# A change to a kernel

A Trainium2 kernel in Tile. Each change is traced through the code before it is run; then its result is given, and at the end why.

## The inputs

From the reference program:

~~~python
D_MODEL = 1024
BATCH = 1
SEQ = 512
DEPTH = 2
A_HEADS = 4
A_DK = 128
A_DV = 128
A_KD = A_HEADS * A_DK
A_WIDTH = A_HEADS * A_DV
A_CHUNK = 64
B_Q_HEADS = 8
B_KV_HEADS = 2
B_HEAD_DIM = 64
B_WIDTH = B_Q_HEADS * B_HEAD_DIM
B_KV_WIDTH = B_KV_HEADS * B_HEAD_DIM
WINDOW = 128
ROPE_DIM = B_HEAD_DIM // 4
ROPE_THETA = 500000.0
AB_IN_WIDTH = 2 * A_KD + 2 * A_WIDTH + B_WIDTH + 2 * B_KV_WIDTH
AB_OUT_WIDTH = A_WIDTH + B_WIDTH
POOL_WINDOWS = (2, 4, 8, 16)
POOL_GROUPS = 4
POOL_GROUP = D_MODEL // POOL_GROUPS
D_FF = 2816
CONV_WIDTH = 3
N_EVEN = (DEPTH + 1) // 2
N_ODD = DEPTH // 2
ALPHA = (2.0 * DEPTH) ** 0.25
BETA = (8.0 * DEPTH) ** -0.25
LN_EPS = 1e-5
RMS_EPS = 1e-6
F32 = jnp.float32
CTX_LEN = 256
GRID_W = 64
N_EVEN_2 = (DEPTH + 1) // 2
N_ODD_2 = DEPTH // 2
N_MOD = 6
EPS = 1e-6
MIX_WIDTH = D_MODEL
FOURIER_WIDTH = MIX_WIDTH // 2
FOURIER_GROUPS = 4
FOURIER_GROUP_DIM = FOURIER_WIDTH // FOURIER_GROUPS
GLA_HEADS = 4
GLA_DV = GLA_VAL_WIDTH // GLA_HEADS
def setup_inputs(seed=0):
    out = dict(first_inputs(seed))
    for name, value in second_inputs(seed + 1).items():
        if name != "x":
            out[name + "_2"] = value
    return out
def setup_inputs(seed=0):
    import zlib
    import numpy as np
    out = dict(_drawn_inputs(seed))
    spreads = {}
    factors = {'hgrn_norm_g': 8.0,
     'attn_sinks': 8.0,
     'pool_scale': 8.0,
     'ffn_conv_b': 8.0,
     'g_norm_mix_2': 3.739,
     'g_norm_ffn_2': 3.175,
     'g_norm_final_2': 2.723,
     'g_gla_out_2': 7.183,
     'g_q_2': 8.0,
     'g_k_2': 8.0,
     'b_ffn_conv_2': 3.739}
    for name, (base, spread) in spreads.items():
        noise = np.random.default_rng([zlib.crc32(name.encode()), seed]).standard_normal(out[name].shape)
        drawn = base * np.exp(spread * noise) if base else spread * noise
        out[name] = __import__('jax').numpy.asarray(drawn.astype(out[name].dtype))
    for name, factor in factors.items():
        out[name] = (out[name] * factor).astype(out[name].dtype)
    return out
~~~

## The kernel

This version passes the check below. Parts that the changes do not touch are left out, as marked.

~~~python
# ... lines 1 to 4 stand in the diff
import concourse.tile as tile
from concourse import mybir
F32 = mybir.dt.float32
F32R = mybir.dt.float32r
I32 = mybir.dt.int32
U8 = mybir.dt.uint8
AF = mybir.ActivationFunctionType
ALU = mybir.AluOpType
PSUM = bass.MemoryType.PSUM
P = 128
D = 1024
KD = 8
T = 512
TC = 256
# ... lines 19 to 21 left out
LN_EPS = 1e-5
EPS = 1e-6
# ... lines 24 to 36 left out
def constants():
# ... lines 38 to 49 left out
    sw = np.zeros((P, 256), np.float32)
# ... lines 51 to 79 left out
    rs = np.ones((P, T), np.float32)
# ... lines 81 to 89 left out
def layout(inp):
# ... lines 91 to 127 left out
    a["g_q"] = vec_layout(g("g_q_2"))[:, 0].copy()
    a["g_k"] = vec_layout(g("g_k_2"))[:, 0].copy()
# ... lines 130 to 136 left out
    return {k: np.ascontiguousarray(v) for k, v in a.items()}
DEBUG = dict(h0a=(128,8,512),oa=(128,4,512),ob=(128,4,512),h0b=(128,8,512),h1b=(128,8,512))
# ... lines 139 to 145 stand in the diff
        self.nc = tc.nc
        self.A = A
        self.n = 0
    def nm(self, s):
        self.n += 1
        return f"{s}_{self.n}"
    def pool(self, es, name, bufs=1, **kw):
        return es.enter_context(self.tc.tile_pool(name=name, bufs=bufs, **kw))
    def t(self, pool, shape, tag, dt=F32, bufs=None):
# ... lines 155 to 161 stand in the diff
        lh, ll = l
        rh, rl = r
        self.mm(out, lh, rh, start, False)
        self.mm(out, lh, rl, False, False)
        self.mm(out, ll, rh, False, stop)
    def mark(self, s):
        MARKS.append((int(self.nc.get_next_instruction_name().split("-")[1]), s))
# ... lines 169 to 176 left out
    def load_mask(self, name, pool=None):
        r = self.raw(self.A[name].rearrange("p a b -> p (a b)"), 1024)
        t = self.t(pool or self.cp, [P, 8, P], "c_" + name, U8)
        self.nc.vector.tensor_copy(t.rearrange("p a b -> p (a b)"), r[:, :1024])
        return t
    def setup(self, es):
        nc = self.nc
        self.cp = self.pool(es, "cp")
        self.wp = self.pool(es, "wp")
        self.xp = self.pool(es, "xp")
# ... lines 187 to 201 stand in the diff
        for _ in range(n):
            while self.fillers:
                try:
                    next(self.fillers[0])
                    break
                except StopIteration:
                    self.fillers.pop(0)
    def drain(self):
        while self.fillers:
            self.tick()
    def raw(self, src, n=2048):
        t = self.t(self.wp, [P, 2048], "raw", bufs=NRAW)
# ... lines 214 to 221 left out
    def piece(self, src, nk=KD):
        r = self.raw(src, nk * 256)[:, :nk * 256].rearrange("p (k c) -> p k c", c=256)
        return lambda j: self.split2(r[:, :, j * P:(j + 1) * P], nk)
# ... lines 225 to 231 left out
    def mod_third(self, M, pad, w, bias, ncol, g):
        nc = self.nc
        acc = self.ps()
        for k in range(KD):
            r = self.raw(w[k * P:(k + 1) * P, g * 2048:(g + 1) * 2048])
            with self.tc.high_priority():
                for q in range(4):
                    self.mm(acc[32 * q:32 * q + 32, :], pad[:, k, :], r[:, q * 512:(q + 1) * 512],
                            k == 0, k == KD - 1, skip_group_check=True, tile_position=(0, 32 * q))
            if k < KD - 1:
                yield
        row = self.nt()
        nc.vector.tensor_copy(row, acc)
        tp = self.ps((P, 4, P))
        for b in range(4):
            nc.tensor.transpose(tp[:, b, :], row[:, b * P:(b + 1) * P], self.ident)
        for i in range(ncol):
            o = M[:, i, g * 16:(g + 1) * 16].rearrange("p (q b) -> p b q", b=4)
            nc.vector.tensor_tensor(out=o, in0=tp[:, :, i::32],
                                    in1=bias[:, g * 16:(g + 1) * 16].rearrange("p (q b) -> p b q", b=4), op=ALU.add)
# ... lines 252 to 320 stand in the diff
                nc.vector.scalar_tensor_tensor(out=t, in0=X[:, k, c0:c0 + n], scalar=A[:, k:k + 1], in1=rs,
                                               op0=ALU.mult, op1=ALU.mult)
            self.finish(oh[:, k, c0:c0 + n], ol[:, k, c0:c0 + n], t, B[:, k:k + 1])
    def finish(self, oh, ol, t, b):
        nc = self.nc
        nc.scalar.activation(oh, t, AF.Identity, bias=b)
        nc.vector.scalar_tensor_tensor(out=ol, in0=t, scalar=b, in1=oh.bitcast(F32), op0=ALU.add, op1=ALU.subtract)
    def split(self, oh, ol, src):
        self.nc.scalar.copy(oh, src)
# ... lines 330 to 335 stand in the diff
            nc.gpsimd.tensor_scalar(out=x, in0=x, scalar1=A[:, k:k + 1], scalar2=B[:, k:k + 1], op0=ALU.mult, op1=ALU.add)
    def hpair(self, n=T):
        return (self.t(self.xp, [P, KD, n], "hH", F32R), self.t(self.xp, [P, KD, n], "hL", F32R))
    def proj(self, ps, w, h, nk=KD):
        for k in range(nk):
            self.mm3(ps, [x[:, k, :] for x in w], [x(k) if callable(x) else x[:, k, :] for x in h], k == 0, k == nk - 1)
    def projT(self, w, h, c0=0, n=T, nk=KD):
        ps = self.ps((P, n))
        self.proj(ps, w, [x[:, :, c0:c0 + n] for x in h], nk)
        return ps
    def pieceK(self, src):
        r = self.raw(src)[:, :].rearrange("p (k c) -> p k c", c=256)
        return [self.split2(r[:, 4 * j:4 * j + 4, :], 4, 256) for j in range(2)]
    def projN(self, src, hs, put):
        ws = self.pieceK(src)
        n = len(hs)
        pss = [self.ps((P, 256)) for _ in range(n)]
        for j in range(2):
            for c in range(n):
                o = pss[c]
                for k in range(4):
                    l, r = [x[:, 4 * j + k, :] for x in hs[c]], [x[:, k, :] for x in ws[j]]
                    st, sp = j == 0 and k == 0, j == 1 and k == 3
                    self.mm3(o, l, r, st, sp)
        for i, ps in enumerate(pss):
            put(i, ps)
    def add_out(self, X, d, c0, n, ps, gv):
# ... lines 363 to 395 stand in the diff
        gmax = max(b - a for a, b in groups)
        with ExitStack() as es:
            gp = self.pool(es, self.nm("ffn"), reuse_waits="tile")
            def finish(f, g, f0, o, n, pu, pv):
                t = gate(gp, f, pu, pv, n)
                self.split(g[0][:, f - f0, o:o + n], g[1][:, f - f0, o:o + n], t)
            def up_group(f0, f1, first):
                g = (self.t(gp, [P, gmax, tot], "gH", F32R, bufs=2), self.t(gp, [P, gmax, tot], "gL", F32R, bufs=2))
                f = f0
                if first:
# ... lines 406 to 408 left out
                    for i in range(nf2):
                        pc = self.piece(up[f0 + i])
# ... lines 411 to 423 left out
                for f in range(f, f1):
                    pc = self.piece(up[f])
# ... lines 426 to 434 left out
            def down_group(f0, f1, g):
                nf = f1 - f0
                for c in range(4):
                    pc = self.piece(dn[c, :, f0:f1, :], nf)
# ... lines 439 to 447 left out
            def last_down(gs):
                f0, f1 = gs[0][0], gs[-1][1]
                nf = f1 - f0
                per = 8 // nf
                ws = []
                for c in range(4):
                    r = self.raw(dn[c, :, f0:f1, :], nf * 256)[:, :nf * 256].rearrange("p (k c) -> p k c", c=256)
                    ws.append(r)
                H = {}
                for d0 in range(0, KD, per):
                    h = self.t(self.wp, [P, 1024], "wh", F32R, bufs=NW)
                    l = self.t(self.wp, [P, 1024], "wl", F32R, bufs=NW)
                    for d in range(d0, d0 + per):
                        o = (d - d0) * nf * P
                        vw = [x[:, o:o + nf * P].rearrange("p (k c) -> p k c", c=P) for x in (h, l)]
                        r = ws[d // 2][:, :, (d % 2) * P:(d % 2 + 1) * P]
                        nc.scalar.copy(vw[0], r)
                        nc.vector.tensor_tensor(out=vw[1], in0=r, in1=vw[0].bitcast(F32), op=ALU.subtract)
                        H[d] = vw
                fs = [(g, f) for a, b, g in gs for f in range(b - a)]
                o = 0
# ... lines 469 to 482 stand in the diff
            for i, (f0, f1) in enumerate(groups):
                g = up_group(f0, f1, i == 0)
# ... lines 485 to 496 stand in the diff
                                               in1=t[:, sh:], op0=ALU.mult, op1=ALU.add)
            nc.scalar.activation(t, t, AF.Silu)
            nc.vector.tensor_tensor(out=t, in0=t, in1=pv, op=ALU.mult)
            return t
        return gate
    def gate2(self, l):
        nc = self.nc
        cw, cb = self.cw2, self.cb2
        def conv(t, ps, f, n):
            nc.scalar.activation(t, ps, AF.Identity, scale=cw[:, l, 1, f:f + 1], bias=cb[:, l, f:f + 1])
            nc.vector.scalar_tensor_tensor(out=t[:, 1:], in0=ps[:, :n - 1], scalar=cw[:, l, 0, f:f + 1],
                                           in1=t[:, 1:], op0=ALU.mult, op1=ALU.add)
# ... lines 509 to 516 stand in the diff
            nc.vector.tensor_tensor(out=t, in0=t, in1=u, op=ALU.mult)
            return t
        return gate
    def head_out(self, dst, o, g, sil, n):
# ... lines 521 to 532 stand in the diff
    def rope_tables(self, C, S):
        nc = self.nc
        pi = self.t(self.np, [P, T], "nt", I32, bufs=NT)
        nc.sync.dma_start(pi, self.A["pos"].rearrange("(o t) -> o t", o=1).broadcast_to([P, T]))
        a, k = self.nt(), self.nt()
# ... lines 538 to 541 left out
        nc.vector.tensor_scalar(out=k, in0=k, scalar1=magic, scalar2=None, op0=ALU.add)
        nc.vector.tensor_scalar(out=k, in0=k, scalar1=-magic, scalar2=None, op0=ALU.add)
# ... lines 544 to 551 left out
        nc.scalar.activation(C, a, AF.Sin, scale=0.5)
# ... lines 553 to 567 left out
    def even1(self, h, X, gv, kind, st):
        nc = self.nc
        A = self.A
        win = A["w_in"]
        sl = lambda j: slice(j * T, (j + 1) * T)
        with ExitStack() as es:
            self.mark("hgrnP")
            ep = self.pool(es, "hgrn", reuse_waits="tile")
# ... lines 576 to 585 left out
            def gates(pr):
# ... lines 587 to 589 left out
                pc = self.piece(win[2 + pr])
                for j in range(2):
# ... lines 592 to 595 left out
                    nc.scalar.activation(k, ps, AF.Sigmoid, scale=-1.0)
                    nc.vector.tensor_scalar(out=f, in0=f, scalar1=om[:, hd:hd + 1], scalar2=lb[:, hd:hd + 1],
                                            op0=ALU.mult, op1=ALU.add)
                    nc.vector.tensor_scalar(out=k, in0=k, scalar1=om[:, hd:hd + 1], scalar2=None, op0=ALU.mult)
                pc = self.piece(win[pr])
                for j in range(2):
                    nc.scalar.copy(q[pr][:, sl(j)], self.projT(pc(j), h))
                self.tick(2)
            gates(0)
            for j in range(2):
                self.projN(win[4 + j], [[x[:, :, c * P:(c + 1) * P] for x in h] for c in range(4)],
# ... lines 607 to 613 stand in the diff
                    nc.scalar.activation(sag[:, pr * 2 + j, :], self.projT(pc(j), h), AF.Silu)
                self.tick()
# ... lines 616 to 628 stand in the diff
            cat = lambda k: [x[:, k % 4, :] for x in (catA, catB)[k // 4]]
            yield from self.outproj(A["w_out"], cat, X, gv, T, kind, st)
    def hgrn_head(self, cp, hd, PI, kk, q, v, sil, dst):
        nc = self.nc
        n = T
        att = self.t(cp, [P, 4, P], "att")
        SE = self.t(cp, [P, n], "SE")
        Qs = [self.t(cp, [P, n], f"lvQ{i}") for i in range(2)]
        Ks = [self.t(cp, [P, n], f"lvK{i}") for i in range(2)]
# ... lines 638 to 674 left out
        for c in range(3):
            sp = self.ps((P, P))
            self.mm(sp, kn[:, c, :], vs(c), True, True)
            S = self.t(cp, [P, P], f"S{c}")
# ... lines 679 to 690 left out
    def swa_inputs(self, h, es):
        nc = self.nc
        win = self.A["w_in"]
        self.mark("swaP")
        sp = self.pool(es, "swa", reuse_waits="tile")
        C, S = self.t(sp, [P, T], "C"), self.t(sp, [P, T], "S")
        self.rope_tables(C, S)
        qr = self.t(sp, [P, 4, T], "qr")
        kr = self.t(sp, [P, T], "kr")
        kp = [[self.t(sp, [P, T], f"kp{a}{b}") for b in range(2)] for a in range(2)]
        vd = self.t(sp, [P, 4, 2, 2, 64], "vd")
        def rope(dst, ps):
            x = self.nt()
            nc.scalar.copy(x, ps)
            rot = self.ps()
            self.mm(rot, self.perm, x, True, True)
            y = self.nt()
            nc.vector.tensor_tensor(out=y, in0=S, in1=rot, op=ALU.mult)
            nc.gpsimd.tensor_tensor(out=x, in0=x, in1=C, op=ALU.mult)
            nc.vector.tensor_tensor(out=dst, in0=x, in1=y, op=ALU.add)
        pc = self.piece(win[10])
        rope(kr, self.projT(pc(0), h))
        vT = self.nt()
        nc.scalar.copy(vT, self.projT(pc(1), h))
        for a in range(2):
            for b in range(2):
                nc.gpsimd.memset(kp[a][b][64 * (1 - b):64 * (1 - b) + 64, :], 0.0)
                nc.scalar.copy(kp[a][b][64 * b:64 * b + 64, :], kr[64 * a:64 * a + 64, :])
        vt = self.ps((P, 4, P))
        for c in range(4):
            nc.tensor.transpose(vt[:, c, :], vT[:, c * P:(c + 1) * P], self.ident)
        for b in range(2):
            nc.scalar.copy(vd[:, :, :, b, :], vt.rearrange("p c (k d) -> p c k d", k=2))
        for j2 in range(2):
            pc = self.piece(win[8 + j2])
            for j in range(2):
                rope(qr[:, j2 * 2 + j, :], self.projT(pc(j), h))
            self.tick(2)
        return sp, qr, kp, vd
    def swa(self, sw, catB, es):
        nc = self.nc
        sp, qr, kp, vd = sw
        for blk in range(4):
            lo = 0 if blk else P
            nk = 2 if blk else 1
            nm = self.t(sp, [P, 8], "nm", bufs=2)
# ... lines 737 to 774 left out
    def first_block(self, X):
        nc = self.nc
        A = self.A
# ... lines 778 to 782 left out
        self.ident = self.t(self.cp0, [P, P], "ident")
        nc.sync.dma_start(self.ident, A["k_ident"])
        self.mark("mod0")
        for _ in third(0, 0):
# ... lines 787 to 807 left out
        self.apply(h, X, 0, T, A0, m(0, 0), None)
        for k in range(KD):
# ... lines 810 to 812 left out
        st = {}
        vec = None
        for c0 in self.even1(h, X, m(0, 2), "ln", st):
            if c0 == 0:
                self.drain()
                self.mark("ln0a")
# ... lines 819 to 825 stand in the diff
        self.fillers += [third(1, 0), third(1, 1), third(1, 2)]
# ... lines 827 to 843 stand in the diff
            raw = self.raw(A["pool_w"].rearrange("p a b c -> p (a b c)")).rearrange("p (g k c) -> p g k c", g=4, k=2)
            W = [self.split2(raw[:, 2 * i:2 * i + 2].rearrange("p g k c -> p (g k) c"), 4, 256) for i in range(2)]
            for i, c0 in enumerate((0, 256)):
                for k in range(KD):
# ... lines 848 to 850 left out
                    nc.vector.scalar_tensor_tensor(out=x, in0=X[:, k, c0:c0 + 256], scalar=a[:, k:k + 1], in1=rss[i],
                                                   op0=ALU.mult, op1=ALU.mult)
                    nc.scalar.activation(x, x, AF.Identity, bias=b[:, k:k + 1])
# ... lines 854 to 856 left out
                    eng = nc.gpsimd if g == 3 else nc.vector
# ... lines 858 to 866 left out
                    nc.vector.scalar_tensor_tensor(out=cur, in0=cur, scalar=1.0 / w, in1=x, op0=ALU.mult, op1=ALU.subtract)
                    self.split(cat[0][:, k, c0:c0 + 256], cat[1][:, k, c0:c0 + 256], cur)
                self.ln_residual(X, c0, 256, ga, ba, rss[i])
                for d in range(KD):
                    g, j = d // 2, d % 2
                    ps = self.ps((P, 256))
                    for k in range(2):
# ... lines 874 to 880 stand in the diff
                self.ln_mid(h, X, c0, vec, st)
        self.dump("h1b", h[0].bitcast(F32))
        self.mark("ffn1_1")
# ... lines 884 to 899 stand in the diff
        A = self.A
        nch = n // P
        win = A["w_ei"]
        with ExitStack() as es:
            self.mark(f"e2P{n}")
            gp = self.pool(es, self.nm("even2"), reuse_waits="tile")
            zr = self.t(gp, [P, KD, 16], "zr")
            nc.sync.dma_start(zr, A["w_ez"])
            zH = self.t(self.wp, [P, 1024], "wh", F32R, bufs=NW).rearrange("p (k c) -> p k c", c=P)
            zL = self.t(self.wp, [P, 1024], "wl", F32R, bufs=NW).rearrange("p (k c) -> p k c", c=P)
# ... lines 910 to 919 left out
            pc = self.piece(win[2])
            for j in range(2):
                nc.scalar.mul(q[:, j, :], self.projT(pc(j), h, 0, n), 0.125)
            pc = self.piece(win[3])
# ... lines 924 to 930 left out
            for p2 in range(2):
                pc = self.piece(win[p2])
# ... lines 933 to 942 left out
            for pr in range(2):
                pc = self.piece(win[6 + pr])
# ... lines 945 to 947 left out
            cat = [self.cat_tile("hL", n), self.cat_tile("hH", n)]
# ... lines 949 to 973 left out
    def gla_pair(self, es0, pr, q, k_, v, zT, sr, cat, n, states, last):
        nc = self.nc
        nch = n // P
        tt = nc.vector.tensor_tensor
        ch = lambda x: x.rearrange("p (c t) -> p c t", t=P)
        with ExitStack() as es:
            gp = self.pool(es, self.nm("gla"), reuse_waits="tile")
# ... lines 981 to 1001 left out
            cs, cb = cum
# ... lines 1003 to 1047 left out
            for d in range(2):
# ... lines 1049 to 1065 left out
                S = None if states is None else states[pr][d]
                Sl = {}
                order = range(nch) if d == 0 else range(nch - 1, -1, -1)
                for i, c in enumerate(order):
# ... lines 1070 to 1078 left out
                    for hh in range(2):
                        s_ = slice(64 * hh, 64 * hh + 64)
                        src = ps[s_, hh * P:(hh + 1) * P]
# ... lines 1082 to 1086 left out
                    S = S2
                Ss.append(Sl)
                fin.append(S)
            for hh in range(2):
                hd = pr * 2 + hh
                op = self.ps((P, nch, P))
                for c in range(nch):
                    terms = [(v[:, c, hd * P:(hd + 1) * P], att[:, c, hh, :])]
                    for d in range(2):
                        if Ss[d][c] is not None:
                            terms.append((Ss[d][c], Qp[d][:, hh, c * P:(c + 1) * P]))
                    for i, (l_, r_) in enumerate(terms):
                        self.mm(op[:, c, :], l_, r_, i == 0, i == len(terms) - 1)
                self.head_out((cat[0][:, hd, :], cat[1][:, hd, :]), op.rearrange("p c t -> p (c t)"),
                              self.g_gla[:, hd:hd + 1], sr[:, hd, :], n)
        return fin
    def qk(self, dst, ps, g, n, C=None, S=None):
# ... lines 1104 to 1117 stand in the diff
        nc.vector.tensor_tensor(out=dst, in0=x, in1=y, op=ALU.add)
    def attention(self, h, hc, X, gv, st):
        nc = self.nc
        A = self.A
        wq = A["w_qkv"]
        NK = TC + T
        with ExitStack() as es:
            self.mark("attnP")
            ap = self.pool(es, "attn", reuse_waits="tile")
# ... lines 1127 to 1134 stand in the diff
            for j in range(2):
                w = pc(j)
                self.qk(kT[:, j, TC:], self.projT(w, h), self.g_k, T, C, S)
                self.qk(kT[:, j, :TC], self.projT(w, hc, 0, TC), self.g_k, TC)
            hs = [[x[:, :, c * P:(c + 1) * P] for x in hc] for c in range(2)] + \
                [[x[:, :, c * P:(c + 1) * P] for x in h] for c in range(4)]
            self.projN(wq[5], hs, lambda c, ps: nc.scalar.copy(v[:, c, :], ps))
            for p2 in range(4):
                pc = self.piece(wq[p2])
                for j in range(2):
                    self.qk(q[:, p2 * 2 + j, :], self.projT(pc(j), h), self.g_q, T, C, S)
# ... lines 1146 to 1152 stand in the diff
                Ps = self.t(sp, [P, 4, NK], "P", bufs=2)
                mx = self.t(sp, [P, 4, 2], "mx", bufs=2)
                sm = self.t(sp, [P, 4, 2], "sm", bufs=2)
                for b in range(4):
                    pss = []
                    for i in range(2):
                        ps = self.ps((P, 384))
                        self.mm(ps, q[:, hd, b * P:(b + 1) * P], kT[:, g, i * 384:(i + 1) * 384], True, True)
                        nc.vector.reduce_max(mx[:, b, i:i + 1], ps, axis=mybir.AxisListType.X)
                        pss.append(ps)
                    nc.vector.tensor_tensor(out=mx[:, b, 0:1], in0=mx[:, b, 0:1], in1=mx[:, b, 1:2], op=ALU.max)
                    nc.vector.tensor_scalar(out=mx[:, b, 0:1], in0=mx[:, b, 0:1], scalar1=-sc, scalar2=None, op0=ALU.mult)
                    for i in range(2):
                        nc.scalar.activation(Ps[:, b, i * 384:(i + 1) * 384], pss[i], AF.Exp, scale=sc,
                                             bias=mx[:, b, 0:1], accum_out=sm[:, b, i:i + 1])
                    nc.vector.tensor_tensor(out=sm[:, b, 0:1], in0=sm[:, b, 0:1], in1=sm[:, b, 1:2], op=ALU.add)
# ... lines 1169 to 1172 left out
                for kb in range(6):
                    tp = self.ps((P, 4, P))
                    for b in range(4):
                        nc.tensor.transpose(tp[:, b, :], Ps[:, b, kb * P:(kb + 1) * P], self.ident)
                    pt = self.nt()
                    nc.scalar.copy(pt, tp.rearrange("p b q -> p (b q)"))
# ... lines 1179 to 1184 stand in the diff
        nc = self.nc
        A = self.A
        for n in ("k_fd", "k_reset", "cw2", "cb2", "g_mix", "g_ffn", "g_fin", "b_gate", "g_gla", "g_q", "g_k"):
            setattr(self, n.removeprefix("k_"), self.load(n))
        self.bmask = self.load_mask("k_bmask")
        self.wgate = self.t(self.cp, [P, 2, 256], "wgate")
# ... lines 1191 to 1194 left out
        self.M2 = [self.t(self.cp, [P, 2, 48], f"M2_{l}") for l in range(2)]
        self.Xc = self.t(self.cp, [P, KD, TC], "Xc")
        nc.sync.dma_start(self.Xc, A["ctxT"])
        return lambda l, g: self.mod_third(self.M2[l], pad, A["mod2"][l], m2b[:, l], 2, g)
    def second_block(self, X):
        nc = self.nc
        A = self.A
        self.drain()
        M = self.M2
        Xc = self.Xc
        m = lambda l, c, i: M[l][:, c, i * KD:(i + 1) * KD]
        def av(g, l, c, i):
            o = self.v("A2")
            nc.vector.scalar_tensor_tensor(out=o, in0=m(l, c, i), scalar=1.0, in1=g, op0=ALU.add, op1=ALU.mult)
# ... lines 1209 to 1223 stand in the diff
        for c0, _ in self.even2(h, X, m(0, 0, 2), T, states, True, "rms", st):
            if c0 == 0:
                self.mark("n21")
                h = self.hpair()
            self.rms(h, X, c0, ax, m(0, 0, 3), st)
# ... lines 1229 to 1235 stand in the diff
            self.mark("ffn2_0")
            h2 = hc2 = None
            for Xs, c0 in self.ffn(A["up2_0"], A["dn2_0"], [(h, X, m(0, 0, 5), T), (hc, Xc, m(0, 1, 5), TC)], gr,
                                   self.gate2(0), "rms", st):
                if Xs is X:
                    if h2 is None:
                        self.drain()
                        ax = av(self.g_mix[:, 1], 1, 0, 1)
                        ac = av(self.g_mix[:, 1], 1, 1, 1)
                        h2 = self.hpair()
                    self.rms(h2, X, c0, ax, m(1, 0, 0), st[id(X)])
                else:
                    hc2 = (self.t(p, [P, KD, TC], "hcH", F32R), self.t(p, [P, KD, TC], "hcL", F32R))
                    self.rms(hc2, Xc, 0, ac, m(1, 1, 0), st[id(Xc)])
            st = {}
            ax = av(self.g_ffn[:, 1], 1, 0, 4)
            first = True
            for c0 in self.attention(h2, hc2, X, m(1, 0, 2), st):
                if first:
                    self.mark("n22")
                    h = self.hpair()
                    first = False
# ... lines 1258 to 1267 stand in the diff
                                               op0=ALU.mult, op1=ALU.mult)
            nc.sync.dma_start(A["out"][:, :, c0:c0 + 256], X[:, :, c0:c0 + 256])
            self.mark("ffn2_1")
def body(nc, tc, A):
    with ExitStack() as es:
        k = K(tc, A)
        k.setup(es)
        X = k.t(k.xp, [P, KD, T], "X")
        k.cp0 = k.cp
        k.cp = k.pool(es, "cp1")
        k.es = es
# ... lines 1279 to 1284 left out
    A = {n: nc.dram_tensor(n, a.shape, mybir.dt.from_np(a.dtype), kind="ExternalInput").ap() for n, a in arrays.items()}
# ... lines 1286 to 1291 left out
~~~

## The check

Each version is built for the chip and then run in the instruction-level simulator with its race detector on. The run must end, and the outputs must be finite and agree with the reference within bounds. A version can fail by a data race, a semaphore race, a deadlock, NaN or inf, wrong values, a read of memory that it has not written, or a refusal by the build. The simulator fills memory that was never written with NaN and refuses most reads of bytes that still belong to an earlier tile. Tile gives a tile its slot at its first write; tiles of one tag take their slots in the order in which the code first writes them, while other ready work may be reordered; a deadlock over slots is found when the kernel is built.

## Change 1, to the kernel above

~~~diff
--- before.py
+++ after.py
@@ -1,4 +1,4 @@
-from contextlib import ExitStack
+from contextlib import ExitStack, contextmanager
 import numpy as np
 import concourse.bass as bass
 import concourse.bacc as bacc
@@ -139,7 +139,8 @@
 MARKS = []
 NRAW = 2
 NW = 4
-NT = 7
+NT = 5
+NPS = dict(ps=6, ss=2)
 class K:
     def __init__(self, tc, A):
         self.tc = tc
@@ -155,7 +156,7 @@
         kw = {} if bufs is None else {"bufs": bufs}
         return pool.tile(shape, dt, tag=tag, name=self.nm(tag), **kw)
     def ps(self, shape=(P, 512), tag="ps"):
-        return self.psum.tile(list(shape), F32, tag=tag, bufs=dict(ps=6, ss=2)[tag], name=self.nm(tag))
+        return self.psum.tile(list(shape), F32, tag=tag, bufs=NPS[tag], name=self.nm(tag))
     def mm(self, out, l, r, start, stop, **kw):
         self.nc.tensor.matmul(out, l, r, start=start, stop=stop, **kw)
     def mm3(self, out, l, r, start, stop):
@@ -187,15 +188,12 @@
         self.np = self.pool(es, "np")
         self.psum = self.pool(es, "psum", 1, space=PSUM)
         self.fillers = []
-        self.ones = self.t(self.cp, [P, P], "ones")
-        nc.vector.memset(self.ones, 1.0 / D)
-        self.ones128 = self.t(self.cp, [P, P], "ones128")
-        nc.vector.memset(self.ones128, 1.0 / P)
-        self.eps = {}
-        for v in (LN_EPS, EPS):
-            e = self.t(self.cp, [P, 1], "eps%g" % v)
-            nc.vector.memset(e, v)
-            self.eps[v] = e
+        self.bn = None
+        for name, w, v in (("ones", P, 1.0), ("ones768", P, 1.0 / 768), ("colD", 1, 1.0 / D), ("col128", 1, 1.0 / P),
+                           ("mhalf", 4, -0.5)):
+            t = self.t(self.cp, [P, w], name)
+            nc.vector.memset(t, v)
+            setattr(self, name, t)
     def nt(self, n=512):
         return self.t(self.np, [P, 512], "nt", bufs=NT)[:, :n]
     def tick(self, n=1):
@@ -252,69 +250,99 @@
         yield
     def v(self, tag, n=KD):
         return self.t(self.cp, [P, n], self.nm("v" + tag))
-    def rstd(self, ms, eps, n):
-        nc = self.nc
-        a = self.nt(n)
-        y = self.nt(n)
-        nc.scalar.activation(a, ms, AF.Ln, bias=self.eps[eps])
-        nc.scalar.activation(y, a, AF.Exp, scale=-0.5)
-        nc.scalar.activation(a, y, AF.Square)
-        nc.vector.scalar_tensor_tensor(out=a, in0=ms, scalar=eps, in1=a, op0=ALU.add, op1=ALU.mult)
-        nc.vector.tensor_scalar(out=a, in0=a, scalar1=-0.5, scalar2=1.5, op0=ALU.mult, op1=ALU.add)
-        nc.vector.tensor_tensor(out=y, in0=y, in1=a, op=ALU.mult)
-        return y
-    def stat(self, st, kind, X, d, c0, n):
-        nc = self.nc
-        x = X[:, d, c0:c0 + n]
-        if kind == "rms":
-            q = self.nt(n)
-            nc.scalar.activation(q, x, AF.Square)
-            x = q
-        key = c0
-        if key not in st:
-            st[key] = [x, None]
-        elif st[key][1] is None:
-            s = self.nt(n)
-            nc.gpsimd.tensor_tensor(out=s, in0=st[key][0], in1=x, op=ALU.add)
-            st[key][1] = s
+    def spread(self, col, nch):
+        nc = self.nc
+        dg = self.t(self.np, [P, 4, P], "dg", bufs=2)[:, :nch, :]
+        nc.vector.tensor_tensor(out=dg, in0=self.ident.rearrange("p (o q) -> p o q", o=1).to_broadcast([P, nch, P]),
+                                in1=col.rearrange("p (c o) -> p c o", o=1).to_broadcast([P, nch, P]), op=ALU.mult)
+        b = self.ps((P, nch * P), "ss")
+        self.mm(b, self.ones, dg.rearrange("p c q -> p (c q)"), True, True)
+        return b
+    def power(self, col, nch):
+        r = self.t(self.np, [P, 4], "rc", bufs=2)[:, :nch]
+        self.nc.gpsimd.tensor_tensor(out=r, in0=col, in1=self.mhalf[:, :nch], op=ALU.pow)
+        return r
+    def token_sums(self, terms, scale):
+        n = terms[0][0].shape[-1]
+        o = self.ps((P, len(terms), n // P), "ss")
+        for i, ts in enumerate(terms):
+            for c in range(n // P):
+                for j, t in enumerate(ts):
+                    self.mm(o[:, i, c:c + 1], t[:, c * P:(c + 1) * P], scale, j == 0, j == len(ts) - 1)
+        return o
+    def feat_rstd(self, sq, n):
+        nch = n // P
+        o = self.token_sums([[sq]], self.col128)
+        c = self.t(self.np, [P, 4], "cc", bufs=2)[:, :nch]
+        self.nc.vector.tensor_scalar(out=c, in0=o[:, 0], scalar1=EPS, scalar2=None, op0=ALU.add)
+        return self.spread(self.power(c, nch), nch)
+    @contextmanager
+    def norm_pool(self):
+        with self.tc.tile_pool(name=self.nm("bn"), bufs=1, reuse_waits="tile") as p:
+            old, self.bn = self.bn, p
+            yield
+            self.bn = old
+    def norm(self, kind, X, c0, n=256):
+        return dict(kind=kind, X=X, c0=c0, n=n, s=None, q=[None, None])
+    def square_sum(self, st, d):
+        nc = self.nc
+        i = d % 2
+        first = st["q"][i] is None
+        q = self.t(self.bn, [P, 256], "s2" if first else "sq", bufs=4 if first else 3)
+        nc.scalar.activation(q, st["X"][:, d, st["c0"]:st["c0"] + st["n"]], AF.Square)
+        if first:
+            st["q"][i] = q
         else:
-            s = st[key][1]
-            nc.gpsimd.tensor_tensor(out=s, in0=s, in1=x, op=ALU.add)
-    def stats(self, kind, X, c0, n, st=None):
-        nc = self.nc
-        if st is None:
-            st = {}
-            for d in range(KD):
-                self.stat(st, kind, X, d, c0, n)
-        m = self.ps((P, n), "ss")
-        self.mm(m, self.ones, st[c0][1], True, True)
-        if kind == "rms":
-            return self.rstd(m, EPS, n)
-        acc = [None, None]
-        prev = [None, None]
+            (nc.vector if i == 0 else nc.gpsimd).tensor_tensor(out=st["q"][i], in0=st["q"][i], in1=q, op=ALU.add)
+    def norm_add(self, st, d):
+        nc = self.nc
+        X, c0, n = st["X"], st["c0"], st["n"]
+        x = lambda k: X[:, k, c0:c0 + n]
+        if st["kind"] == "rms":
+            self.square_sum(st, d)
+            return
+        if d == 1:
+            st["s"] = self.t(self.bn, [P, 256], "s1", bufs=2)
+            nc.gpsimd.tensor_tensor(out=st["s"], in0=x(0), in1=x(1), op=ALU.add)
+        elif d > 1:
+            if d > 5:
+                nc.vector.tensor_tensor(out=x(d), in0=x(d), in1=st["m"], op=ALU.subtract)
+            nc.gpsimd.tensor_tensor(out=st["s"], in0=st["s"], in1=x(d), op=ALU.add)
+        if d == 5:
+            m = st["m"] = self.ps((P, n), "ss")
+            self.mm(m, self.ones768, st["s"], True, True)
+            for k in range(6):
+                nc.vector.tensor_tensor(out=x(k), in0=x(k), in1=m, op=ALU.subtract)
+                self.square_sum(st, k)
+            nc.vector.scalar_tensor_tensor(out=st["s"], in0=m, scalar=-6.0, in1=st["s"], op0=ALU.mult, op1=ALU.add)
+        if d > 5:
+            self.square_sum(st, d)
+    def norm_end(self, st):
+        nc = self.nc
+        X, c0, n = st["X"], st["c0"], st["n"]
+        nch = n // P
+        cc = self.t(self.np, [P, 4], "cc", bufs=2)
+        if st["kind"] == "rms":
+            o = self.token_sums([st["q"]], self.colD)
+            c = cc[:, :nch]
+            nc.vector.tensor_scalar(out=c, in0=o[:, 0], scalar1=EPS, scalar2=None, op0=ALU.add)
+            return self.spread(self.power(c, nch), nch)
+        o = self.token_sums([[st["s"]], st["q"]], self.colD)
+        m, c = cc[:, :nch], cc[:, 2:2 + nch]
+        nc.vector.tensor_copy(m, o[:, 0])
+        mb = self.spread(m, nch)
+        nc.vector.tensor_tensor(out=c, in0=m, in1=m, op=ALU.mult)
+        nc.vector.scalar_tensor_tensor(out=c, in0=o[:, 1], scalar=LN_EPS, in1=c, op0=ALU.add, op1=ALU.subtract)
+        rb = self.spread(self.power(c, nch), nch)
         for k in range(KD):
             x = X[:, k, c0:c0 + n]
-            nc.vector.tensor_tensor(out=x, in0=x, in1=m, op=ALU.subtract)
-            q = self.nt(n)
-            nc.scalar.activation(q, x, AF.Square)
-            i = 0 if k < 5 else 1
-            eng = nc.vector if i == 0 else nc.gpsimd
-            if prev[i] is None:
-                prev[i] = q
-            elif acc[i] is None:
-                acc[i] = q
-                eng.tensor_tensor(out=q, in0=prev[i], in1=q, op=ALU.add)
-            else:
-                eng.tensor_tensor(out=acc[i], in0=acc[i], in1=q, op=ALU.add)
-        ms = self.ps((P, n), "ss")
-        self.mm(ms, self.ones, acc[0], True, False)
-        self.mm(ms, self.ones, acc[1], False, True)
-        return self.rstd(ms, LN_EPS, n)
+            nc.vector.tensor_tensor(out=x, in0=x, in1=mb, op=ALU.subtract)
+        return rb
     def apply(self, out, X, c0, n, A, B, rs):
         nc = self.nc
         oh, ol = out
         for k in range(KD):
-            t = self.nt(n)
+            t = self.nt(n) if rs is None else self.t(self.bn, [P, 256], "ap", bufs=3)[:, :n]
             if rs is None:
                 nc.vector.tensor_scalar(out=t, in0=X[:, k, c0:c0 + n], scalar1=A[:, k:k + 1], scalar2=None, op0=ALU.mult)
             else:
@@ -330,6 +358,9 @@
         self.nc.vector.tensor_tensor(out=ol, in0=src, in1=oh.bitcast(F32), op=ALU.subtract)
     def ln_residual(self, X, c0, n, A, B, rs):
         nc = self.nc
+        rc = self.t(self.bn, [P, 256], "rs", bufs=2)[:, :n]
+        nc.scalar.copy(rc, rs)
+        rs = rc
         for k in range(KD):
             x = X[:, k, c0:c0 + n]
             nc.gpsimd.tensor_tensor(out=x, in0=x, in1=rs, op=ALU.mult)
@@ -363,33 +394,34 @@
         x = X[:, d, c0:c0 + n]
         self.nc.vector.scalar_tensor_tensor(out=x, in0=ps, scalar=gv[:, d:d + 1], in1=x, op0=ALU.mult, op1=ALU.add)
     def outproj(self, src, cat, X, gv, n, kind, st):
-        nh = n // 2 if n == T else n
-        todo = []
-        for cb in range(4):
-            pc = self.piece(src[cb])
-            for j in range(2):
-                d = cb * 2 + j
-                w = pc(j)
-                if d < 6:
-                    ps = self.ps((P, n))
+        with self.norm_pool():
+            nh = 256
+            todo = []
+            for c0 in range(0, n, nh):
+                st[c0] = self.norm(kind, X, c0)
+            for cb in range(4):
+                pc = self.piece(src[cb])
+                for j in range(2):
+                    d = cb * 2 + j
+                    w = pc(j)
+                    if d < 6:
+                        ps = self.ps((P, n))
+                        for k in range(KD):
+                            self.mm3(ps, [x[:, k, :] for x in w], cat(k), k == 0, k == KD - 1)
+                        self.add_out(X, d, 0, n, ps, gv)
+                        for c0 in range(0, n, nh):
+                            self.norm_add(st[c0], d)
+                    else:
+                        todo.append((d, w))
+                    self.tick()
+            for c0 in range(0, n, nh):
+                for d, w in todo:
+                    ps = self.ps((P, nh))
                     for k in range(KD):
-                        self.mm3(ps, [x[:, k, :] for x in w], cat(k), k == 0, k == KD - 1)
-                    self.add_out(X, d, 0, n, ps, gv)
-                    if kind:
-                        for c0 in range(0, n, nh):
-                            self.stat(st, kind, X, d, c0, nh)
-                else:
-                    todo.append((d, w))
-                self.tick()
-        for c0 in range(0, n, nh):
-            for d, w in todo:
-                ps = self.ps((P, nh))
-                for k in range(KD):
-                    self.mm3(ps, [x[:, k, :] for x in w], [x[:, c0:c0 + nh] for x in cat(k)], k == 0, k == KD - 1)
-                self.add_out(X, d, c0, nh, ps, gv)
-                if kind:
-                    self.stat(st, kind, X, d, c0, nh)
-            yield c0
+                        self.mm3(ps, [x[:, k, :] for x in w], [x[:, c0:c0 + nh] for x in cat(k)], k == 0, k == KD - 1)
+                    self.add_out(X, d, c0, nh, ps, gv)
+                    self.norm_add(st[c0], d)
+                yield c0
     def ffn(self, up, dn, segs, groups, gate, kind, st, nticks=1, nlast=1):
         nc = self.nc
         tot = sum(s[3] for s in segs)
@@ -469,14 +501,14 @@
                 for h, X, gv, n in segs:
                     nh = min(n, 256)
                     for c0 in range(0, n, nh):
+                        st[id(X)][c0] = self.norm(kind, X, c0)
                         for d in range(KD):
                             ps = self.ps((P, nh))
                             for i, (g, f) in enumerate(fs):
                                 self.mm3(ps, [x[:, i, :] for x in H[d]], [x[:, f, o + c0:o + c0 + nh] for x in g],
                                          i == 0, i == nf - 1)
                             self.add_out(X, d, c0, nh, ps, gv)
-                            if kind:
-                                self.stat(st[id(X)], kind, X, d, c0, nh)
+                            self.norm_add(st[id(X)][c0], d)
                         yield X, c0
                     o += n
             prev = []
@@ -485,12 +517,13 @@
                 if prev and i < len(groups) - nlast + 1:
                     down_group(*prev.pop())
                 prev.append((f0, f1, g))
-            yield from last_down(prev)
+            with self.norm_pool():
+                yield from last_down(prev)
     def gate1(self, l):
         nc = self.nc
         cw, cb = self.cw1, self.cb1
         def gate(gp, f, pu, pv, n):
-            t = self.t(gp, [P, n], f"t{n}", bufs=2)
+            t = self.t(gp, [P, T], "t", bufs=2)[:, :n]
             nc.scalar.activation(t, pu, AF.Identity, scale=cw[:, l, 2, f:f + 1], bias=cb[:, l, f:f + 1])
             for j, sh in ((1, 1), (0, 2)):
                 nc.vector.scalar_tensor_tensor(out=t[:, sh:], in0=pu[:, :n - sh], scalar=cw[:, l, j, f:f + 1],
@@ -509,8 +542,8 @@
             nc.vector.scalar_tensor_tensor(out=t[:, :n - 1], in0=ps[:, 1:], scalar=cw[:, l, 2, f:f + 1],
                                            in1=t[:, :n - 1], op0=ALU.mult, op1=ALU.add)
         def gate(gp, f, pg, pv, n):
-            t = self.t(gp, [P, n], f"t{n}", bufs=2)
-            u = self.t(gp, [P, n], f"u{n}", bufs=2)
+            t = self.t(gp, [P, T], "t", bufs=2)[:, :n]
+            u = self.t(gp, [P, T], "u", bufs=2)[:, :n]
             conv(t, pg, f, n)
             nc.scalar.activation(t, t, AF.Silu)
             conv(u, pv, NF + f, n)
@@ -521,12 +554,11 @@
         nc = self.nc
         sq = self.nt(n)
         nc.scalar.activation(sq, o, AF.Square)
-        ms = self.ps((P, n))
-        self.mm(ms, self.ones128, sq, True, True)
-        rs = self.rstd(ms, EPS, n)
-        nc.vector.scalar_tensor_tensor(out=rs, in0=o, scalar=g, in1=rs, op0=ALU.mult, op1=ALU.mult)
-        nc.vector.tensor_tensor(out=rs, in0=rs, in1=sil, op=ALU.mult)
-        self.split(dst[0], dst[1], rs)
+        rs = self.feat_rstd(sq, n)
+        y = self.nt(n)
+        nc.vector.scalar_tensor_tensor(out=y, in0=sil, scalar=g, in1=rs, op0=ALU.mult, op1=ALU.mult)
+        nc.vector.tensor_tensor(out=y, in0=y, in1=o, op=ALU.mult)
+        self.split(dst[0], dst[1], y)
     def cat_tile(self, tag, n):
         t = self.t(self.xp, [P, 2, 4, n], tag, F32R)
         return t[:, 0], t[:, 1]
@@ -607,7 +639,8 @@
                            lambda c, ps: nc.scalar.copy(v[:, c, j * 256:(j + 1) * 256], ps))
                 self.tick()
             gates(1)
-            sw = self.swa_inputs(h, es)
+            es2 = es.enter_context(ExitStack())
+            sw = self.swa_inputs(h, es2)
             for pr in range(2):
                 pc = self.piece(win[6 + pr])
                 for j in range(2):
@@ -616,13 +649,14 @@
             self.mark("hgrnC")
             catA = self.cat_tile("hH", T)
             catB = self.cat_tile("hL", T)
-            cp = self.pool(es, "hgrnc", reuse_waits="tile")
+            cp = self.pool(es2, "hgrnc", reuse_waits="tile")
             for hd in range(4):
                 self.hgrn_head(cp, hd, PI[hd // 2][:, sl(hd % 2)], kk[hd // 2][:, sl(hd % 2)], q[hd // 2][:, sl(hd % 2)], v,
                                sag[:, hd, :], (catA[0][:, hd, :], catA[1][:, hd, :]))
                 self.tick(2)
             self.mark("swaC")
             self.swa(sw, catB, es)
+            es2.close()
             self.dump("oa", catA[0].bitcast(F32))
             self.dump("ob", catB[0].bitcast(F32))
             self.mark("out1")
@@ -819,7 +853,7 @@
                 vec = scaled(0, 0, m(0, 4), m(0, 3))
                 h = self.hpair()
             self.ln_mid(h, X, c0, vec, st)
-        groups = [(0, 3), (3, 6), (6, 9), (9, 12), (12, 15), (15, 18), (18, 20), (20, 22)]
+        groups = [(0, 6), (6, 12), (12, 18), (18, 22)]
         self.dump("h0b", h[0].bitcast(F32))
         self.cp = self.pool(self.es, "cp2", reuse_waits="tile")
         third2 = self.second_setup()
@@ -827,17 +861,18 @@
         st = {id(X): {}}
         self.mark("ffn1_0")
         rss = []
-        for _, c0 in self.ffn(A["up1_0"], A["dn1_0"], [(h, X, m(0, 5), T)], groups, self.gate1(0), "ln", st, nlast=2):
+        for _, c0 in self.ffn(A["up1_0"], A["dn1_0"], [(h, X, m(0, 5), T)], groups, self.gate1(0), "ln", st):
             if c0 == 0:
                 self.drain()
-            rss.append(self.stats("ln", X, c0, 256, st[id(X)]))
+            rss.append(self.norm_end(st[id(X)][c0]))
         self.mark("pool")
         a, b, ga, ba = scaled(0, 1, m(1, 1), m(1, 0))
         gsc = self.v("gs")
         nc.vector.tensor_tensor(out=gsc, in0=m(1, 2), in1=self.pool_s, op=ALU.mult)
         vec = scaled(1, 0, m(1, 4), m(1, 3))
-        st = {}
+        st = {c0: self.norm("ln", X, c0) for c0 in (0, 256)}
         with ExitStack() as es:
+            es.enter_context(self.norm_pool())
             tp = self.pool(es, "pm", reuse_waits="tile")
             hh = self.t(tp, [P, KD, T], "ph")
             cat = (self.t(tp, [P, KD, T], "pcH", F32R), self.t(tp, [P, KD, T], "pcL", F32R))
@@ -874,7 +909,7 @@
                         self.mm3(ps, [x[:, 2 * (g % 2) + k, j * P:(j + 1) * P] for x in W[g // 2]],
                                  [x[:, 2 * g + k, c0:c0 + 256] for x in cat], k == 0, k == 1)
                     self.add_out(X, d, c0, 256, ps, gsc)
-                    self.stat(st, "ln", X, d, c0, 256)
+                    self.norm_add(st[c0], d)
             self.mark("ln1a")
             h = self.hpair()
             for c0 in (0, 256):
@@ -884,16 +919,20 @@
         st = {id(X): {}}
         self.fillers += [third2(0, i) for i in range(3)]
         self.third2 = third2
-        for _, c0 in self.ffn(A["up1_1"], A["dn1_1"], [(h, X, m(1, 5), T)], groups, self.gate1(1), "ln", st, nlast=2):
-            rs = self.stats("ln", X, c0, 256, st[id(X)])
+        for _, c0 in self.ffn(A["up1_1"], A["dn1_1"], [(h, X, m(1, 5), T)], groups, self.gate1(1), "ln", st):
+            rs = self.norm_end(st[id(X)][c0])
             self.ln_residual(X, c0, 256, self.ln_g[:, 1, 1], self.ln_b[:, 1, 1], rs)
     def ln_mid(self, h, X, c0, vec, st):
         a, b, ga, ba = vec
-        rs = self.stats("ln", X, c0, 256, st)
+        rs = self.norm_end(st[c0])
         self.apply(h, X, c0, 256, a, b, rs)
         self.ln_residual(X, c0, 256, ga, ba, rs)
     def rms(self, h, X, c0, A, B, st=None, n=256):
-        rs = self.stats("rms", X, c0, n, st)
+        if st is None:
+            st = {c0: self.norm("rms", X, c0)}
+            for d in range(KD):
+                self.norm_add(st[c0], d)
+        rs = self.norm_end(st[c0])
         self.apply(h, X, c0, n, A, B, rs)
     def even2(self, h, X, gv, n, states, last, kind, st):
         nc = self.nc
@@ -1104,14 +1143,14 @@
         nc = self.nc
         sq = self.nt(n)
         nc.scalar.activation(sq, ps, AF.Square)
-        ms = self.ps((P, n))
-        self.mm(ms, self.ones128, sq, True, True)
-        rs = self.rstd(ms, EPS, n)
+        x = self.nt(n)
+        nc.scalar.activation(x, ps, AF.Identity, scale=g)
+        rs = self.feat_rstd(sq, n)
         if C is None:
-            nc.vector.scalar_tensor_tensor(out=dst, in0=ps, scalar=g, in1=rs, op0=ALU.mult, op1=ALU.mult)
+            nc.vector.tensor_tensor(out=dst, in0=x, in1=rs, op=ALU.mult)
             return
-        x, y = rs, self.nt(n)
-        nc.vector.scalar_tensor_tensor(out=x, in0=ps, scalar=g, in1=rs, op0=ALU.mult, op1=ALU.mult)
+        y = self.nt(n)
+        nc.vector.tensor_tensor(out=x, in0=x, in1=rs, op=ALU.mult)
         nc.vector.tensor_tensor(out=y[0:64], in0=x[64:], in1=S[64:], op=ALU.mult)
         nc.vector.tensor_tensor(out=y[64:], in0=x[0:64], in1=S[0:64], op=ALU.mult)
         nc.gpsimd.tensor_tensor(out=x, in0=x, in1=C, op=ALU.mult)
@@ -1127,8 +1166,10 @@
             kT = self.t(ap, [P, 2, NK], "kT")
             v = self.t(ap, [P, 6, 256], "v")
             q = self.t(ap, [P, 8, T], "q")
-            C = self.t(ap, [P, T], "axC")
-            S = self.t(ap, [P, T], "axS")
+            es3 = es.enter_context(ExitStack())
+            rp = self.pool(es3, "attn_r", reuse_waits="tile")
+            C = self.t(rp, [P, T], "axC")
+            S = self.t(rp, [P, T], "axS")
             nc.sync.dma_start(C, A["k_axC"])
             nc.sync.dma_start(S, A["k_axS"])
             pc = self.piece(wq[4])
@@ -1146,7 +1187,9 @@
                 self.tick()
             cat = self.hpair()
             self.mark("attnC")
-            sp = self.pool(es, "attn_s", reuse_waits="tile")
+            es3.close()
+            es2 = es.enter_context(ExitStack())
+            sp = self.pool(es2, "attn_s", reuse_waits="tile")
             sc = float(P) ** -0.5
             for hd in range(8):
                 g = hd // 4
@@ -1179,6 +1222,7 @@
                     self.mm(op, v[:, kb, g * P:(g + 1) * P], pt, kb == 0, kb == 5)
                 self.split(cat[0][:, hd, :], cat[1][:, hd, :], op)
                 self.tick()
+            es2.close()
             self.mark("ao")
             yield from self.outproj(A["w_ao"], lambda k: [x[:, k, :] for x in cat], X, gv, T, "rms", st)
     def second_setup(self):
@@ -1209,15 +1253,19 @@
             return o
         self.mark("ctxn")
         hc = self.hpair(TC)
-        self.rms(hc, Xc, 0, av(self.g_mix[:, 0], 0, 1, 1), m(0, 1, 0))
+        with self.norm_pool():
+            self.rms(hc, Xc, 0, av(self.g_mix[:, 0], 0, 1, 1), m(0, 1, 0))
         stc = {}
         for c0, fin in self.even2(hc, Xc, m(0, 1, 2), TC, None, False, "rms", stc):
             states = fin
+            rsc = self.t(self.cp, [P, TC], "rsc")
+            nc.scalar.copy(rsc, self.norm_end(stc[0]))
         self.mark("n20")
         h = self.hpair()
         ax = av(self.g_mix[:, 0], 0, 0, 1)
-        for c0 in (0, 256):
-            self.rms(h, X, c0, ax, m(0, 0, 0))
+        with self.norm_pool():
+            for c0 in (0, 256):
+                self.rms(h, X, c0, ax, m(0, 0, 0))
         st = {}
         ax = av(self.g_ffn[:, 0], 0, 0, 4)
         ac = av(self.g_ffn[:, 0], 0, 1, 4)
@@ -1229,7 +1277,8 @@
         with ExitStack() as es:
             p = self.pool(es, "hcf", reuse_waits="tile")
             hc = (self.t(p, [P, KD, TC], "hcH", F32R), self.t(p, [P, KD, TC], "hcL", F32R))
-            self.rms(hc, Xc, 0, ac, m(0, 1, 3), stc)
+            with self.norm_pool():
+                self.apply(hc, Xc, 0, TC, ac, m(0, 1, 3), rsc)
             gr = [(0, 2), (2, 4)] + [(i, i + 3) for i in range(4, 22, 3)]
             st = {id(X): {}, id(Xc): {}}
             self.fillers += [self.third2(1, i) for i in range(3)]
@@ -1258,10 +1307,10 @@
                 self.rms(h, X, c0, ax, m(1, 0, 3), st)
         st = {id(X): {}}
         self.mark("ffn2_1")
-        for _, c0 in self.ffn(A["up2_1"], A["dn2_1"], [(h, X, m(1, 0, 5), T)], [(0, 3), (3, 6), (6, 9), (9, 12), (12, 15), (15, 18), (18, 20), (20, 22)],
-                              self.gate2(1), "rms", st, nlast=2):
+        for _, c0 in self.ffn(A["up2_1"], A["dn2_1"], [(h, X, m(1, 0, 5), T)], [(0, 6), (6, 12), (12, 18), (18, 22)],
+                              self.gate2(1), "rms", st):
             self.mark("nf")
-            rs = self.stats("rms", X, c0, 256, st[id(X)])
+            rs = self.norm_end(st[id(X)][c0])
             for k in range(KD):
                 x = X[:, k, c0:c0 + 256]
                 nc.vector.scalar_tensor_tensor(out=x, in0=x, scalar=self.g_fin[:, k:k + 1], in1=rs,
~~~

### Trace

1. Hunks in order.
- Import `contextmanager`. `NT` 7 to 5. `NPS` restates the PSUM tags (`ps` 6, `ss` 2).
- `setup`: `ones` becomes 1.0. New `ones768`, `colD`, `col128`, `mhalf`. `ones128` and `eps` go.
- `rstd`, `stat`, `stats` give way to `spread`, `power`, `token_sums`, `feat_rstd`, `norm_pool`, `norm`, `square_sum`, `norm_add`, `norm_end`. Tags: `dg`, `rc`, `cc` (2 each, `np`); `s2` 4, `sq` 3, `s1` 2, `ap` 3, `rs` 2 (`bn`).
- `apply` takes `ap` tiles; `ln_residual` copies `rs` to SBUF.
- `outproj` and `last_down` run inside a `norm_pool`. Gates use `[P, T]` tiles sliced to n.
- `head_out` and `qk` use `feat_rstd`.
- `even1` and `attention` close pools early (`es2`, `es3`).
- FFN groups go to six wide with `nlast=1`. `second_block` keeps `rsc`.

2. `spread` arithmetic. `dg[p,c,q] = ident[p,q]*col[p,c]`; with an all-1.0 `ones` as stationary, the output at column c*128+q is `col[q,c]` on every partition. The old `ones` held 1/D, so a remaining old user would be off by 1024. Printed users are only `spread`; left-out lines cannot be checked. `ident` is loaded by `nc.sync.dma_start(self.ident, A["k_ident"])` in `first_block`, before `even1`, so the read has a writer.

3. `token_sums` shapes. Stationary `t[:, c*P:(c+1)*P]` is 128 by 128, moving `scale` is `[128,1]`, output `o[:, i, c:c+1]`: tokens on partitions. For the LN call the tile is (128,2,2), 16 bytes of one bank. Could a later group's `start` spoil an earlier one, since `first_mm` clears the bits of the whole bank? The j loop ends one group before the next begins. Clearing touches bits and not data, as the Trainium skill's PSUM page says, so finished columns stay. The two-term q groups would suffer only if two of their matmuls swapped on TensorE; within one tensor Tile keeps TensorE queue order, and MATMULs complete in program order. No break follows.

4. LN algebra. At d=5, `s` holds the sum of x0..x5, and `ones768` gives the mean m over 768 features. x0..x5 each lose m, and `s` becomes s-6m. For d=6 and 7 the code subtracts m first, then adds to `s` and squares. So `s` and `q` both describe shifted data. `norm_end` takes mean from `o[:,0]`, variance+eps as `o[:,1]+LN_EPS-m*m`, then subtracts `mb` from X. This equals ordinary LN. `mhalf` gives power -0.5 on a positive value. RMS uses 1/1024 plus `EPS`; `feat_rstd` uses 1/128. Values agree.

5. Operand legality. `power` on gpsimd reads `cc` and `mhalf`, both SBUF. The gpsimd adds in `norm_add` and `square_sum` read X, `s`, `q`, all SBUF. The result of `spread` is PSUM: who reads it on gpsimd? `ln_residual` would, but `nc.scalar.copy(rc, rs)` comes first and its gpsimd multiply uses `rc`. In `head_out`, sil (SBUF) with rs (PSUM), then y (SBUF) with o (PSUM): one PSUM input each. `qk` has x in SBUF and rs in PSUM. Every VectorE instruction has at most one PSUM tensor. Whether the builder takes `ALU.pow` on gpsimd is not settled by the Trainium skill; it stays as a risk.

6. `ss` slots in `outproj`, LN. First writes: m0, m256 (both at d=5), then o0, mb0, rb0, o256, mb256, rb256. m0's last read is the d=7 subtract for c0=0, before the yield, so o0 gets its slot. Can mb0 get one while m256 waits for later code? The o0 readers, `tensor_copy(m, o[:, 0])` and the stt reading `o[:, 1]`, need only `m`, not mb0, so o0 can retire without mb0. rb0 takes a slot after the eight mb0 subtracts. One slot alone suffices. rb0 is read by `apply`, which writes the new `hH`, freed only after the c0=256 matmuls read cat; those need `ps` slots, weights and X columns 256 on, none of them behind `ss`. That reordering over `hH` (xp, one slot) was already needed by the passing code, now with m256's readers on the same ready path. No cycle.

7. `rss` holds two `norm_end` results in PSUM. Run: ffn1_0 c0=0 leaves rb0 held. c0=256: m256 takes the other slot, freed at d=7; o256 takes it; its readers again do not need mb256; mb256 follows, then rb256. Now both slots are held. In the pool stage `m` is wanted at d=5: for i=0 the copy in `ln_residual(..., rss[i])` precedes the d loop and is rb0's last printed read. m0 takes that slot. For i=1 rb256 ends likewise, and m256 follows. The suspicion of a slot deadlock falls on that copy line.

8. `bn` tags. `outproj` keeps two norms: `s1` 2 of 2, `s2` 2x2=4 of 4, `sq` freed by each add. In `ffn2_0` three norms run in turn; each `norm_end` frees its `s2` before the third needs them. `self.bn` is set wherever `apply` with rs or `ln_residual` is called: inside suspended `outproj`, inside `last_down`, in the pool's `es.enter_context(self.norm_pool())`, and in the three explicit `with` blocks of `second_block`. The c0=0 consumer runs while the generator is suspended, so `bn` is live.

9. FFN groups. (0,6): piece nf=6 reads 1536 of 2048 raw columns; a `wh` piece needs 768 of 1024. Last group (18,22): nf=4, per=2, 2*4*128=1024 columns, four `wh` tiles for `NW`=4. Before, two groups of two gave the same numbers. With `nlast=1`, `i < 4` always, so i=3 sends (12,18) down and one group remains. `fs` has four entries, matching `i == nf - 1`. Lines for `nf2` in `up_group` are left out.

10. Space. gH and gL: 6*512*4*2*2 = 98304 bytes, up 49152. `bn` is 14 KiB, t and u 8 KiB, wp 48, xp 48, np 10+4 plus little: about 180 KiB with 96 for g. The cp pools (Xc 8 KiB and small tables) are not fully printed, so the total cannot be formed against about 208 KiB; some 28 KiB is left for them.

11. Early pool closes. `swa` and `hgrnc` are in `es2`, closed after `self.swa(...)`; cat lives in `xp`. `swa` still receives `es`; a pool opened there in left-out lines would break nesting, but none is printed. C and S are last used by `qk` on q, before `es3.close()`. `rsc` is written from `norm_end(stc[0])` before `apply` reads it.

12. `NT`=5. `qk` holds sq, x, y; `head_out` sq, y; rope vT, x, y; printed `rope_tables` pi, a, k. At most three in printed code, and the long-held sums have left `nt`. Left-out users are not shown.

13. Weighing. No printed line yields a fault. The riskiest new access is the PSUM-held `rss` in two `ss` slots, closed by `nc.scalar.copy(rc, rs)` before the d=5 allocation. Residual risk is a build refusal over space or gpsimd pow, then a slot deadlock. The forecast is a pass.

Verdict before the run: it passes the check (chance of passing: 75 in 100).

### Result

The version passed the check.

## Why change 1 passed

A near version deadlocked:

~~~text
DeadlockException: Deadlock detected!
Tile sq_2041_12115 (needed by I-12116, InstActivation from kernel.py::290) is waiting for a slot of tag 'sq' of pool 'bn_2021' (bufs=4); all of that tag's slots are held by sq_2026_12041, sq_2028_12044, sq_2033_12077, sq_2035_12080.
Tile wh_2143_12867 (needed by I-12869, InstTensorCopy from kernel.py::217) is waiting for a slot of tag 'wh' of pool 'wp' (bufs=4); all of that tag's slots are held by wh_2115_12501, wh_2117_12505, wh_2122_12513, wh_2124_12517.
Tile raw_2157_13006 (needed by I-13007, InstDMACopy from kernel.py::212) is waiting for a slot of tag 'raw' of pool 'wp' (bufs=2); all of that tag's slots are held by raw_2142_12865, raw_2156_13000.
[cut]
~~~

From that version to this one:

~~~diff
--- before.py
+++ after.py
@@ -284,17 +284,15 @@
             self.bn = old
     def norm(self, kind, X, c0, n=256):
-        return dict(kind=kind, X=X, c0=c0, n=n, s=None, q=[None, None], one=[None, None])
+        return dict(kind=kind, X=X, c0=c0, n=n, s=None, q=[None, None])
     def square_sum(self, st, d):
         nc = self.nc
-        q = self.t(self.bn, [P, 256], "sq", bufs=4)
+        i = d % 2
+        first = st["q"][i] is None
+        q = self.t(self.bn, [P, 256], "s2" if first else "sq", bufs=4 if first else 3)
         nc.scalar.activation(q, st["X"][:, d, st["c0"]:st["c0"] + st["n"]], AF.Square)
-        i = d % 2
-        if st["q"][i] is None:
-            st["q"][i] = self.t(self.bn, [P, 256], "s2", bufs=4)
-            st["one"][i] = q
+        if first:
+            st["q"][i] = q
         else:
-            in0 = st["q"][i] if st["one"][i] is None else st["one"][i]
-            (nc.vector if i == 0 else nc.gpsimd).tensor_tensor(out=st["q"][i], in0=in0, in1=q, op=ALU.add)
-            st["one"][i] = None
+            (nc.vector if i == 0 else nc.gpsimd).tensor_tensor(out=st["q"][i], in0=st["q"][i], in1=q, op=ALU.add)
     def norm_add(self, st, d):
         nc = self.nc
~~~

The tightest place is `square_sum` inside `outproj` with two RMS norms open, c0 = 0 and c0 = 256. Each norm keeps one running square per parity of d, so four tiles live at once. The line `"s2" if first else "sq", bufs=4 if first else 3` puts exactly those four in tag `s2`. A tile of `sq` lives only until the add that follows it, so a later square always finds a slot.

In the near version every square, the first included, came from `sq` with `bufs=4`, and `st["one"][i] = q` kept the first until the add of d + 2. After d = 0 and d = 1 in both halves, four firsts fill the tag. The square of d = 2 needs a fifth slot, while the add that would free a first reads that very square. The message fits: `sq_2041` waits, and `sq_2026`, `sq_2028`, `sq_2033`, `sq_2035` hold all slots. The gaps in the name counter match two halves of d = 0, two of d = 1, then d = 2. The waits on `wh` and `raw` are likely downstream.

The deciding rule, that a tile takes a slot at its first write and holds it until its last access, comes from the checker's description and the message. The build found the cycle, so no program reached a chip.

The trace in hindsight. The forecast was right. Step 8 decided it: "`s2` 2x2=4 of 4, `sq` freed by each add". Step 13 ranked `rss` as riskiest instead.

Step 10 is false in three figures. "6*512*4*2*2 = 98304 bytes" is 49152; "up 49152" is up 24576, from groups of three; "96 for g" is 48 KiB. The stated total of about 180 KiB is right only with 48: 48 + 14 + 8 + 48 + 48 + 14.

The pass settles for the build and simulator the doubts over `ALU.pow` on gpsimd, the space, `NT = 5`, the `nf2` lines and `swa` receiving `es`. Steps 9 to 12 rested partly on left-out lines for these.

To carry over. When a change accumulates in pool tiles, count per tag the tiles that stay live until a later iteration, over all accumulations open at once, and check that the operand which would release them does not need a slot of the same full tag.
